# A change to a kernel

A Trainium2 kernel in raw Bass. Each change is traced through the code before it is run; then its result is given, and at the end why.

## The inputs

From the reference program:

~~~python
D_MODEL = 1024
BATCH = 1
SEQ = 256
DEPTH = 2
N_META = 16
CHUNK = 128
PAD = CHUNK - N_META
EPS = 1e-6
NEG_INF = -1e30
D_FF = 2816
FOX_HEADS = 8
FOX_DIM = 64
FOX_W = FOX_HEADS * FOX_DIM
GDN_HEADS = 4
GDN_DK = 128
GDN_DV = 128
GDN_CONV = 4
GDN_QKW = GDN_HEADS * GDN_DK
GDN_VW = GDN_HEADS * GDN_DV
GDN_QKV = 2 * GDN_QKW + GDN_VW
HYB_SIZES = (FOX_W, FOX_W, FOX_W, FOX_HEADS, GDN_QKV, GDN_HEADS, GDN_HEADS, GDN_VW)
HYB_IN = 3 * FOX_W + FOX_HEADS + GDN_QKV + 2 * GDN_HEADS + GDN_VW
MIX_W = FOX_W + GDN_VW
RWKV_HEAD = 64
RWKV_HEADS = D_MODEL // RWKV_HEAD
RWKV_DECAY_LORA = 64
RWKV_A_LORA = 64
RWKV_GATE_LORA = 160
RWKV_GN_EPS = 64e-5
_first_inputs = first_inputs
_narrow_inputs = first_inputs
ATTN_HEADS = 8
HEAD_DIM = 64
ATTN_W = ATTN_HEADS * 2 * HEAD_DIM
Q_BLOCK = 128
LRU_W = D_MODEL
LRU_BLOCKS = 8
LRU_BW = LRU_W // LRU_BLOCKS
LRU_C = 8.0
CONV_W = 4
N_BRANCH = 2
IN_COLS = 3 * ATTN_W + 2 * LRU_W + N_BRANCH * D_MODEL
PEER_HEADS = 8
N_KEYS = 128
def setup_inputs(seed=0):
    out = dict(first_inputs(seed))
    for name, value in second_inputs(seed + 1).items():
        if name != "x":
            out[name + "_2"] = value
    return out
def setup_inputs(seed=0):
    import zlib
    import numpy as np
    out = dict(_drawn_inputs(seed))
    spreads = {}
    factors = {'lambda_qk_2': 3.553,
     'subln_g_2': 29.877,
     'conv_b_2': 6.587,
     'gate_a_b_2': 23.674,
     'gate_x_b_2': 22.879}
    for name, (base, spread) in spreads.items():
        noise = np.random.default_rng([zlib.crc32(name.encode()), seed]).standard_normal(out[name].shape)
        drawn = base * np.exp(spread * noise) if base else spread * noise
        out[name] = __import__('jax').numpy.asarray(drawn.astype(out[name].dtype))
    for name, factor in factors.items():
        out[name] = (out[name] * factor).astype(out[name].dtype)
    return out
~~~

## The kernel

This version passes the check below. Parts that the changes do not touch are left out, as marked.

~~~python
import itertools
import math
from collections import namedtuple
from contextlib import ExitStack, contextmanager
import numpy as np
import concourse.bass as bass
from concourse import mybir
F32 = mybir.dt.float32
U32 = mybir.dt.uint32
ALU = mybir.AluOpType
ACT = mybir.ActivationFunctionType
AX = mybir.AxisListType.X
P = 128
D = 1024
KD = D // P
SEQ = 256
META = 16
T = SEQ + META
FF = 2816
KF = FF // P
EPS = 1e-6
FOX_H, FOX_D = 8, 64
GDN_H, GDN_D = 4, 128
CONV = 4
RWKV_H, RWKV_N = 16, 64
RWKV_PAIRS = RWKV_H // 2
GN_EPS = 64e-5
C = 64
# ... lines 29 to 34 stand in the diff
SLOT = REGION // 2
def named(**items):
    return namedtuple("Named", items)(**items)
def columns(spec):
    at, out = 0, {}
    for name, n in spec:
        out[name] = (at, n)
        at += n
    return out, at
VEC, NV = columns([
# ... lines 45 to 49 left out
CONST, NCONST = columns([
    ("ident", P), ("ones", P), ("spread_one", KD * P), ("pick_one", 2 * KD - 1),
    ("ones64", P), ("levels", LEVELS * C), ("strict", C), ("incl", C),
    ("causal", P), ("eye64", C), ("sign", 1), ("reset", TP), ("reset_all", TP), ("sel", FOX_H * P), ("sel_g64", GDN_H * C),
    ("spread_two", KD * P), ("pick_two", 4 * KD - 2),
])
NKEPT = CONST["ones64"][0]
def constant(cst, name, rows=slice(None), first=0, n=None):
    kept, early = cst
    at, wide = CONST[name]
    at, wide = at + first, wide if n is None else n
    return kept[rows, at:at + wide] if at < NKEPT else early[rows, at - NKEPT:at - NKEPT + wide]
def constants():
    c = np.zeros((P, NCONST), np.float32)
    def put(name, rows, value):
        at, n = CONST[name]
# ... lines 66 to 71 left out
    level = [(j >> (l + 1) == i >> (l + 1)) & ((i >> l) % 2 == 1) & ((j >> l) % 2 == 0) for l in range(LEVELS)]
# ... lines 73 to 86 left out
    for name, first, heads, wide, value in (("sel", ROW_F, FOX_H, P, -8.0), ("sel_g64", ROW_A, GDN_H, C, 1.0),
                                            ("sel", ROW_A, GDN_H, P, 1.0), ("sel", ROW_B, GDN_H, P, 1.0),
                                            ("spread_one", 0, KD, P, 1.0), ("spread_two", 0, 2 * KD, P // 2, 1.0)):
        at, n = CONST[name]
# ... lines 91 to 93 left out
class Steps:
    def __init__(self, eng, sem):
        self.eng, self.sem, self.n, self.calls = eng, sem, 0, 0
# ... lines 97 to 102 left out
    def loop(self, count, per):
        base, calls = self.n, self.calls
        with self.eng.Fori(0, count) as i:
            self.n = base + i * per
            yield i
        assert self.calls - calls == per, (self.calls - calls, per)
        self.n = base + count * per
@contextmanager
def phase(nc, *names, shared=(), gathers=False):
    with ExitStack() as ctx:
        sems = {n: ctx.enter_context(nc.semaphore(n)) for n in ("act_step", "dve_step", "pool_step") + names}
        with nc.Block() as block:
            yield block, named(**sems)
        if gathers:
            nc.gpsimd.dma_reset()
            nc.all_engine_barrier()
        for s in (*sems.values(), *shared):
            nc.sync.sem_clear(s)
        nc.all_engine_barrier()
class Weights:
# ... lines 123 to 125 left out
    def slot(self, region, s, wide):
        at = region * REGION + s * SLOT
        return self.ring[:, at:at + wide]
    def first(self, eng, region, tile, wide):
# ... lines 130 to 136 left out
def vec(ctx_vec, name, first=0, n=None):
    at, wide = VEC[name]
# ... lines 139 to 162 left out
        mm = pe.matmul(out[0:rows, :], pick, src[:, m, :], start=(m == 0), stop=(m == tiles - 1))
# ... lines 164 to 183 left out
def first_block(nc, a, w, x, xn, norm, late_const, cst, vcs, psum, psum_all):
    def const(name, rows=slice(None), first=0, n=None):
        return constant(cst, name, rows, first, n)
    ones, ident, ones64 = const("ones"), const("ident"), const("ones64")
# ... lines 188 to 206 left out
    def ffn(g, n, cols, gain, side_loads=()):
        wide = cols.stop - cols.start
        with nc.sbuf_tensor(f"hidden_{n}", [P, KF, wide], F32) as hid, nc.sbuf_tensor(f"gate_{n}", [P, 2, wide], F32) as gate:
# ... lines 210 to 268 left out
    def blocks(groups):
        return [(slice(q, q + C), slice(g * C, (g + 1) * C)) for g in range(groups) for q in (0, C)]
    def hold(pe, S, *waits):
        for sem, value in waits:
            pe.wait_ge(sem, value)
        pe.sem_inc(S.held, 1)
    STREAMS = 2
    def stream_columns(groups, s):
        n = groups * C // STREAMS
        return slice(s * n, (s + 1) * n)
    def solve_pe(pe, S, c, groups, b, banks_of):
        def products(s, out, left, right, done):
            first = stream_columns(groups, s).start
            for g in range(groups // STREAMS):
                for q in (slice(0, C), slice(C, P)):
                    mm = pe.matmul(out[q, g * C:(g + 1) * C], left(q, slice(first + g * C, first + (g + 1) * C)),
                                   right(q, slice(first + g * C, first + (g + 1) * C)), start=True, stop=True)
            mm.then_inc(done, 1)
        X, XT, Y = (lambda t: lambda q, sl: t[q, sl])(b.X), (lambda t: lambda q, sl: t[q, sl])(b.XT), (lambda t: lambda q, sl: t[q, sl])(b.Y)
        for s in range(STREAMS):
            hold(pe, S, (S.xt_ready, c * LEVELS * STREAMS + s + 1))
            products(s, banks_of[s][2], XT, lambda q, sl: ident[q, q], S.x_product)
        for l in range(1, LEVELS):
            for s in range(STREAMS):
                hold(pe, S, (S.x_ready, (c * (LEVELS - 1) + l - 1) * STREAMS + s + 1))
                products(s, banks_of[s][0], lambda q, sl: b.NL[q, l, sl], X, S.y_product)
            for s in range(STREAMS):
                hold(pe, S, (S.y_ready, (c * (LEVELS - 1) + l - 1) * STREAMS + s + 1), (S.xt_ready, (c * LEVELS + l - 1) * STREAMS + s + 1))
                products(s, banks_of[s][1], Y, XT, S.xt_product)
                if l < LEVELS - 1:
                    products(s, banks_of[s][2], XT, Y, S.x_product)
    def solve_act(act, S, c, groups, b, banks_of):
        for l in range(1, LEVELS):
            for s in range(STREAMS):
                act.wait_ge(S.y_product, (c * (LEVELS - 1) + l - 1) * STREAMS + s + 1)
                act.activation(b.Y[:, stream_columns(groups, s)], banks_of[s][0], ACT.Copy).then_inc(S.y_ready, 1)
    def solve_dve(dve, S, step, c, groups, b, banks_of, beside=None):
        masks = const("levels").rearrange("p (l i) -> p l i", l=LEVELS)
        n3 = b.NT.rearrange("p (g i) -> p g i", g=groups)
        def level(l):
            return dve.tensor_tensor(b.NL[:, l, :].rearrange("p (g i) -> p g i", g=groups), n3,
                                     masks[:, l, :].unsqueeze(1).to_broadcast([P, groups, C]), ALU.mult)
        step(level(0))
        eye = const("eye64").unsqueeze(1).to_broadcast([P, groups // STREAMS, C])
        for s in range(STREAMS):
            cols = stream_columns(groups, s)
            dve.tensor_tensor(b.XT[:, cols].rearrange("p (g i) -> p g i", i=C), b.NL[:, 0, cols].rearrange("p (g i) -> p g i", i=C),
                              eye, ALU.add).then_inc(S.xt_ready, 1)
        for l in range(1, LEVELS):
            last = level(l)
        if beside is not None:
            beside()
        for s in range(STREAMS):
            dve.wait_ge(S.x_product, c * (LEVELS - 1) * STREAMS + s + 1)
            dve.tensor_copy(b.X[:, stream_columns(groups, s)], banks_of[s][2]).then_inc(S.x_ready, 1)
        for l in range(1, LEVELS):
            for s in range(STREAMS):
                cols = stream_columns(groups, s)
                dve.wait_ge(S.xt_product, (c * (LEVELS - 1) + l - 1) * STREAMS + s + 1)
                if l < LEVELS - 1:
                    dve.wait_ge(S.x_product, (c * (LEVELS - 1) + l) * STREAMS + s + 1)
                    dve.wait_ge(S.x_ready, (c * (LEVELS - 1) + l - 1) * STREAMS + s + 1)
                    dve.tensor_tensor(b.X[:, cols], b.X[:, cols], banks_of[s][2], ALU.add).then_inc(S.x_ready, 1)
                dve.wait_ge(S.xt_ready, (c * LEVELS + l - 1) * STREAMS + s + 1)
                dve.tensor_tensor(b.XT[:, cols], b.XT[:, cols], banks_of[s][1], ALU.add).then_inc(S.xt_ready, 1)
        dve.wait_ge(S.xt_ready, (c + 1) * LEVELS * STREAMS)
    SOLVE = ("held", "xt_ready", "x_ready", "y_ready", "y_product", "xt_product", "x_product")
    def solver_buffers(cx, groups, name, Y, NL=None):
        n = groups * C
        sb = lambda k, shape: cx.enter_context(nc.sbuf_tensor(f"{name}_{k}", shape, F32))
        return named(NT=sb("NT", [P, n])[:, :], NL=sb("NL", [P, LEVELS, n]) if NL is None else NL[:, 0:LEVELS * n].rearrange("p (l n) -> p l n", l=LEVELS), X=sb("X", [P, n]), XT=sb("XT", [P, n]), Y=Y[:, 0:n])
    def hybrid(g):
# ... lines 341 to 343 left out
        with ExitStack() as cx:
# ... lines 345 to 439 left out
            with ExitStack() as c2:
# ... lines 441 to 523 left out
                with ExitStack() as c4:
                    sb4 = lambda n, shape: c4.enter_context(nc.sbuf_tensor(n, shape, F32))
                    BLOCKS = NC * GDN_H // 2
# ... lines 527 to 554 left out
                    with phase(nc, *SOLVE, "negated", "decay_scores", "scores", "decays", "d_exp", "turned", "turned_in", "attn_ready", "r_product", "r_ready",
# ... lines 556 to 569 left out
                                step(dve.tensor_tensor(blocks3(dmat[:, :]), blocks3(dmat[:, :]), const("incl").unsqueeze(1).to_broadcast([P, BLOCKS, C]), ALU.mult))
# ... lines 571 to 614 left out
                        def _(act):
# ... lines 616 to 621 left out
                            def take_out(c):
                                act.wait_ge(S.o_product, c + 1)
                                act.activation(ot[:, pair(c), :], psum[c % 2][:, 0:2 * P].rearrange("p (g n) -> p g n", g=2), ACT.Copy).then_inc(S.o_read, 1)
# ... lines 625 to 637 left out
                        def _(pe):
# ... lines 639 to 646 left out
                            def products(kind, right):
                                for c in range(NC):
                                    for h, g_, q in heads:
                                        mm = pe.matmul(score_block(kind, 2 * c + g_)[q, :], gk[:, h, tokens(c)], right[:, h, tokens(c)], start=True, stop=True)
                                mm.then_inc(S.scores, 1)
# ... lines 652 to 676 left out
                            for c in range(NC):
                                before = state[:, c % 2, :, :]
# ... lines 679 to 707 left out
            with ExitStack() as c6:
# ... lines 709 to 713 left out
                scores = lambda u: psum_all[:, (u % 2) * 1024:(u % 2 + 1) * 1024].rearrange("p (j k) -> p j k", j=2)
                turned = lambda j, m: psum[4][:, (2 * j + m) * P:(2 * j + m + 1) * P] if m < 2 else psum[5][:, j * P:(j + 1) * P]
                with phase(nc, "forgets", "forgets_in", "biased", "fox_scores", "added", "shifted", "exps", "probs", "turned", "turned_in", "fox_out", "fox_read") as (block, S):
# ... lines 717 to 758 left out
                    def _(dve):
                        step = Steps(dve, S.dve_step)
                        def take_out(u):
                            hp, n = units[u]
                            t0, tn = TOK_TILES[n]
                            dve.wait_ge(S.fox_out, u + 1)
                            dve.tensor_copy(mixed[:, hp, t0:t0 + tn], psum[6 + u % 2][:, 0:tn]).then_inc(S.fox_read, 1)
# ... lines 766 to 772 left out
                        for u, (hp, n) in enumerate(units):
# ... lines 774 to 780 left out
                            if u >= 2:
                                dve.wait_ge(S.turned, u - 1)
# ... lines 783 to 792 left out
                            dve.tensor_tensor(s, s, st[0:tn, 2, :].unsqueeze(2).to_broadcast(wide), ALU.mult).then_inc(S.probs, 1)
# ... lines 794 to 796 left out
                    def _(act):
# ... lines 798 to 804 left out
                        for h in range(FOX_H):
                            act.wait_ge(S.forgets, h + 1)
                            act.activation(plain[:, h, :], psum[4 + h % 4][:, 0:T], ACT.Copy).then_inc(S.forgets_in, 1)
                        for u, (hp, n) in enumerate(units):
                            t0, tn = TOK_TILES[n]
                            exps(u)
                            act.wait_ge(S.turned, u + 1)
# ... lines 812 to 814 left out
                            last = act.activation(pt[:, :, 0:min(n + 1, 2), 0:tn], both[:, :, 0:min(n + 1, 2), 0:tn], ACT.Copy) if n else \
                                act.activation(pt[0:tn, :, 0, 0:tn], both[0:tn, :, 0, 0:tn], ACT.Copy)
                            if n == 2:
                                km = TOK_TILES[2][1]
                                last = act.activation(pt[0:km, :, 2, 0:tn], psum[5][0:km, 0:2 * P].rearrange("p (j t) -> p j t", j=2)[:, :, 0:tn], ACT.Copy)
                            last.then_inc(S.turned_in, 1)
            with phase(nc, *NEXT_NORM, "tile_ready", "bank_free", shared=w.landed[(g + 1) % 2]) as (block, S):
# ... lines 822 to 826 left out
                    gemm_pe(pe, w, (g + 1) % 2, KD // 2, 2, mixed, banks[0:4], S.tile_ready, S.bank_free)
                @block.scalar
                def _(act):
                    squares_act(act, S, S.bank_free, 4, whole)
                @block.vector
# ... lines 832 to 838 stand in the diff
        k, v, gate = flat(kept.k), flat(kept.v), flat(kept.gate)
        rows = lambda t, n: t.rearrange("p (k m) -> p k m", m=n)
        return named(w1=rows(v[:, 0:512], 64), g2=v[:, 512:1536], g2b=v[0:32, 1536:2560], a1=rows(k[:, 0:512], 64),
                     w2a2=rows(k[0:64, 512:2560], D), g1=rows(gate[:, 0:KD * 160], 160))
    def rwkv(g, kept, lora):
        banks = [b[:, 0:T] for b in psum]
        MU_R, MU_W, MU_K, MU_V, MU_A, MU_G = range(6)
# ... lines 846 to 852 stand in the diff
                mix_a, mix_b = sb("mix_a", [P, KD, T], c0), sb("mix_b", [P, KD, T], c0)
                hw = bonus[0:64, 0:2, :]
                temp = norm.squares
                hg = temp[:, 0, :], temp[0:32, 1, :]
                ring = norm.sums[:, :], norm.rs[:, :]
                DECAY_OUT, RATE_OUT, GATE_IN, GATE_OUT, KK_SUM, RK_SUM, SIDE = 2, 10, 18, 20, 28, 36, 36
                side_bank = lambda n: banks[4 + n % 4]
                with phase(nc, *NORM, "mixed_w", "mixed_a", "mixed_k", "mixed_g", "mixed_v", "mixed_r", "side", "side_read", "k_ready", "k_free",
# ... lines 861 to 868 left out
                    def _(pe):
# ... lines 870 to 872 left out
                        def project(which, m, src, mixed, ready):
                            region = (g + which) % 2
                            if m % 2 == 0:
                                pe.wait_ge(w.landed[region][m // 2 % 2], 16 * (which // 2 * 2 + m // 4 + 1))
# ... lines 877 to 882 left out
                        def sum_bonus(m):
# ... lines 884 to 888 left out
                            pe.matmul(side_bank(RK_SUM + m), ones64, bonus[:, m, :], start=True, stop=True).then_inc(S.rk_sums, 1)
# ... lines 890 to 896 left out
                        for which, first in enumerate((DECAY_OUT, RATE_OUT)):
                            for m in range(KD):
                                if m == 0:
                                    pe.wait_ge(S.side_read, which + 1)
                                side_free(first + m)
                                pe.matmul(side_bank(first + m), lora.w2a2[:, which, m * P:(m + 1) * P], hw[:, which, :], start=True, stop=True).then_inc(S.side, 1)
# ... lines 903 to 1018 left out
                    def _(act):
# ... lines 1020 to 1024 left out
                        for first, to, bias in ((DECAY_OUT, cum, "w0"), (RATE_OUT, a_, "a0")):
                            for m in range(KD):
                                act.wait_ge(S.side, first + m + 1)
                                act.activation(to[:, m, 0:T], side_bank(first + m), ACT.Sigmoid, bias=vec(vcs, bias, m, 1)).then_inc(S.side_read, 1)
# ... lines 1029 to 1035 left out
                        act.activation(decay_mid[:, :, :], decay_mid[:, :, :], ACT.Exp, scale=-FALL)
                        act.activation(decay_end[:, :, :], decay_end[:, :, :], ACT.Exp, scale=-FALL)
# ... lines 1038 to 1041 left out
                        for m in range(KD):
                            act.wait_ge(S.side, GATE_OUT + m + 1)
                            act.activation(gate[:, m, :], side_bank(GATE_OUT + m), ACT.Copy).then_inc(S.side_read, 1)
                        def square_key(m):
# ... lines 1046 to 1048 left out
                            act.activation(temp[:, m % 2, :], kk[:, m, 0:T], ACT.Square).then_inc(S.kk_squares, 1)
                        square_key(0)
                        act.wait_ge(S.grown_read, KD)
                        for m in range(KD):
                            act.wait_ge(S.v_ready, m + 1)
                            act.activation(v[:, m, 0:T], banks[m % 4], ACT.Copy).then_inc(S.v_free, 1)
# ... lines 1055 to 1058 left out
                                act.wait_ge(S.kk_done, m - 1)
                            act.activation(ring[m % 2], side_bank(KK_SUM + m), ACT.Sqrt, bias=EPS).then_inc(S.kk_root, 1)
                            act.sem_inc(S.side_read, 1)
                        act.wait_ge(S.v_free, KD)
            with ExitStack() as c3:
# ... lines 1064 to 1179 stand in the diff
                with phase(nc, "sums", "centred", "y_squares", "variances", "y_root", "y_inverse", "y_spread") as (block, S):
                    @block.tensor
                    def _(pe):
                        for m in range(KD):
                            pe.matmul(tail_banks[m], ones64, yt[:, m, tail], start=True, stop=True).then_inc(S.sums, 1)
# ... lines 1185 to 1190 left out
                    def _(act):
                        act.wait_ge(S.centred, 1)
                        act.activation(sq[:, :, :], yt[:, :, tail], ACT.Square).then_inc(S.y_squares, 1)
# ... lines 1194 to 1196 left out
                    def _(dve):
                        step = Steps(dve, S.dve_step)
                        dve.wait_ge(S.sums, KD)
                        for m in range(KD):
                            last = dve.scalar_tensor_tensor(out=yt[:, m, tail], in0=tail_banks[m], scalar=-1.0 / RWKV_N, in1=yt[:, m, tail], op0=ALU.mult, op1=ALU.add)
# ... lines 1202 to 1204 left out
                        for m in range(KD):
                            dve.wait_ge(S.y_spread, m + 1)
                            last = dve.scalar_tensor_tensor(out=yt[:, m, tail], in0=yt[:, m, tail], scalar=vec(vcs, "ln_w", m, 1), in1=tail_banks[m],
# ... lines 1208 to 1214 left out
                with phase(nc, *NEXT_NORM, "tile_ready", "bank_free", shared=w.landed[(g + 3) % 2]) as (block, S):
# ... lines 1216 to 1225 left out
                    def _(dve):
                        dve.sem_inc(S.bank_free, 4)
# ... lines 1228 to 1231 left out
    with ExitStack() as late:
        kept = type(rwkv_keep)(*(late.enter_context(nc.sbuf_tensor(f"rw_{n}", shape, F32)) for n, shape in zip(rwkv_keep._fields, rwkv_keep)))
# ... lines 1234 to 1265 left out
BATCH = 4
# ... lines 1267 to 1272 left out
def constants2():
# ... lines 1274 to 1276 left out
    at, n = CONST2["alibi"]
    bias = np.where(rel[:, None, :] >= 0, -8.0 * slopes[None, :, None] * rel[:, None, :], 8 * NEG)
    c[:, at:at + n] = bias.reshape(P, n)
    at, n = CONST2["iota"]
    c[:, at:at + n] = np.arange(n)
    at, n = CONST2["alpha"]
    c[:, at:at + n] = ALPHA * np.eye(P)
    return c
def second_block(nc, a, w, h, spare, cst, psum, psum_all):
    with ExitStack() as ctx:
        vcs = ctx.enter_context(nc.sbuf_tensor("vec2_sb", [P, NV2], F32))
        cst2 = ctx.enter_context(nc.sbuf_tensor("const2_sb", [P, NCONST2], F32))
        small = ctx.enter_context(nc.sbuf_tensor("small2", [P, 8, KD], F32))
# ... lines 1290 to 1294 left out
        def const(name):
            return constant(cst, name)
        def vec2(name, first=0, n=None):
            at, wide = VEC2[name]
            return vcs[:, at + first:at + first + (wide if n is None else n)]
        ones, ident = const("ones"), const("ident")
# ... lines 1301 to 1335 left out
        with nc.Fori(0, DEPTH) as l:
            tile = {n: (lambda i, n=n: a[n][l, i]) for n in ("w_in2", "br_attn", "br_lru", "w_out2", "peer_q")}
            with ExitStack() as mixer:
# ... lines 1339 to 1347 left out
                with nc.sbuf_tensor("wv2", [P, KD, D], F32) as wv:
                    with phase(nc, "tile_ready", "bank_free", "vectors", "v_weights", "v_ready", "soft_exp", "soft_log", "lam_sums", "lam_exp",
# ... lines 1350 to 1382 left out
                        def _(dve):
# ... lines 1384 to 1391 left out
                            e, ln, u, one, q = (small[:, n, :] for n in range(5))
# ... lines 1393 to 1924 left out
    at = np.cumsum([0, 512, 512, 512, 8, 1536, 4, 4, 512])
# ... lines 1926 to 1987 left out
        xn = ctx.enter_context(nc.sbuf_tensor("xn", [P, KD, T], F32))
        kept = ctx.enter_context(nc.sbuf_tensor("cst", [P, NKEPT], F32))
        w = Weights(nc, ctx)
        psum_all = ctx.enter_context(nc.psum_tensor("psum_all", [P, 8 * 512], F32))
        psum = [psum_all[:, n * 512:(n + 1) * 512] for n in range(8)]
# ... lines 1993 to 2050 left out
~~~

## The check

Each version is built for the chip and then run in the instruction-level simulator with its race detector on. The run must end, and the outputs must be finite and agree with the reference within bounds. A version can fail by a data race, a semaphore race, a deadlock, NaN or inf, wrong values, a read of memory that it has not written, or a refusal by the build. The simulator fills memory that was never written with NaN and refuses most reads of bytes that still belong to an earlier tile.

## Change 1, to the kernel above

~~~diff
--- before.py
+++ after.py
@@ -29,6 +29,7 @@
 NC = -(-T // C)
 TP = NC * C
 LEVELS = 6
+LAST_LEVELS = (T - (NC - 1) * C - 1).bit_length()
 TOK_TILES = [(0, P), (P, P), (2 * P, T - 2 * P)]
 NEG = -1e30
 REGION = 5632
@@ -832,7 +833,7 @@
                 def _(dve):
                     dve.sem_inc(S.bank_free, 4)
                     add_back(dve, S, 1.0, banks[0:4], S.tile_ready, S.bank_free, whole, vec(vcs, "ffn_norm", KD, KD))
-    rwkv_keep = named(**{n: [P, KD, T] for n in ("gate", "bonus")}, **{n: [P, KD, TP] for n in ("r", "k", "v", "a", "kk")},
+    rwkv_keep = named(**{n: [P, KD, T] for n in ("gate", "bonus")}, **{n: [P, KD, TP] for n in ("k", "v", "a")}, kk_r=[P, 2, KD, TP],
                       decay_end=[P, KD, NC], decay_mid=[P, KD, NC])
     def lora_weights(kept):
         flat = lambda t: t[:, :, :].rearrange("p m t -> p (m t)")
@@ -846,7 +847,8 @@
         FALL = math.exp(-0.5)
         with ExitStack() as cx:
             sb = lambda n, shape, where=cx: where.enter_context(nc.sbuf_tensor(n, shape, F32))
-            gate, bonus, r, k, v, a_, kk, decay_end, decay_mid = kept
+            gate, bonus, k, v, a_, kk_r, decay_end, decay_mid = kept
+            kk, r = kk_r[:, 0, :, :], kk_r[:, 1, :, :]
             with ExitStack() as c0:
                 cum = sb("rw_cum", [P, KD, TP], c0)
                 xx = sb("xx", [P, KD, T], c0)
@@ -1064,116 +1066,251 @@
                 yt = v
                 with ExitStack() as c4:
                     G = RWKV_PAIRS
-                    arc = sb("arc", [P, G, 2 * C], c4)
-                    dup = {n: sb(f"{n}_dup", [P, G, 2, C], c4) for n in "bkv"}
-                    tok = {n: sb(f"{n}_tok", [P, G, C], c4) for n in "bkv"}
-                    rb, ak, rk = (sb(n, [P, G * C], c4) for n in ("arb_t", "aak_t", "ark_t"))
-                    rhs, U, state, scaled = (sb(n, [P, G, C], c4) for n in ("rw_rhs", "rw_u", "rw_state", "rw_scaled"))
-                    fac = sb("rw_fac", [P, 2, KD], c4)
-                    sv = solver_buffers(c4, G, "rw", xn[:, :, :].rearrange("p k t -> p (k t)"))
-                    solver_banks = [[psum[n][:, 0:G * C // STREAMS] for n in stream] for stream in ((0, 1, 2), (7, 6, 3))]
-                    pairs = [(g_, slice(q, q + C)) for g_ in range(G) for q in (0, C)]
-                    two = lambda n: psum_all[:, n * 512:(n + 2) * 512].rearrange("p (g i) -> p g i", g=G)
-                    one = lambda n: psum[n][:, :].rearrange("p (g i) -> p g i", g=G)
-                    with phase(nc, *SOLVE, "dve_held", "chunk_in", "scores", "scores_read", "turned", "turned_in", "rhs_product", "rhs_ready", "u_product",
-                               "u_ready", "y_out", "y_read", "s_product", "scaled_ready") as (block, S):
+                    n = G * C
+                    tok = {name: sb(f"{name}_tok", [P, 2, G, C], c4) for name in "bkv"}
+                    rb, ak, rk = (sb(name, [P, 2, n], c4) for name in ("arb_t", "aak_t", "ark_t"))
+                    rhs, U = (sb(name, [P, G, C], c4) for name in ("rw_rhs", "rw_u"))
+                    scaled = sb("rw_scaled", [P, 2, G, C], c4)
+                    carry = sb("rw_carry", [P, KD, NC], c4)
+                    NT, X = (sb(f"rw_{name}", [P, n], c4) for name in ("NT", "X"))
+                    NL = sb("rw_NL", [P, LEVELS - 1, n], c4)
+                    XT = sb("rw_XT", [P, 2, n], c4)
+                    Y = xn[:, :, :].rearrange("p k t -> p (k t)")[:, 0:n]
+                    tokens = lambda c: slice(c * C, (c + 1) * C)
+                    cols = [stream_columns(G, s) for s in range(STREAMS)]
+                    yx_bank, xt_bank = ([psum[i][:, 0:n // STREAMS] for i in two_banks] for two_banks in ((0, 2), (1, 3)))
+                    heads = [(g_, q) for g_ in range(G) for q in (slice(0, C), slice(C, P))]
+                    score_bank = psum_all[:, 4 * 512:6 * 512].rearrange("p (g n i) -> p g n i", g=G, n=2)
+                    bank6, bank7 = (psum[i][:, :].rearrange("p (g i) -> p g i", g=G) for i in (6, 7))
+                    turn_bank = {"b": bank6, "k": bank7, "v": bank6}
+                    depth = [LEVELS - 1] * (NC - 1) + [LAST_LEVELS - 1]
+                    before = lambda c, extra: STREAMS * sum(d + extra for d in depth[:c])
+                    x_count = lambda c, l, s: before(c, 0) + STREAMS * l + s + 1
+                    y_count = lambda c, l, s: before(c, 0) + STREAMS * (l - 1) + s + 1
+                    xt_count = lambda c, l, s: before(c, 1) + STREAMS * l + s + 1
+                    solved = lambda c: xt_count(c, depth[c], STREAMS - 1)
+                    with phase(nc, "carry_ready", "scores", "scores_read", "xt_ready", "x_ready", "y_ready", "x_product", "y_product", "xt_product", "levels_ready",
+                               "turned", "turned_in", "rhs_product", "rhs_ready", "u_product", "u_ready", "s_product", "scaled_ready", "y_out", "y_read") as (block, S):
                         @block.vector
                         def _(dve):
                             step = Steps(dve, S.dve_step)
-                            step(dve.memset(state[:, :, :], 0.0))
-                            b3 = lambda m: const(m).unsqueeze(1).to_broadcast([P, G, C])
-                            m3 = lambda t: t.rearrange("p (g i) -> p g i", i=C)
-                            def copy_doubled(at):
-                                for name, src in (("b", a_), ("k", k), ("v", v)):
-                                    for d in range(2):
-                                        dve.tensor_copy(dup[name][:, :, d, :], src[:, :, at])
-                            def copy_paired(at):
-                                dve.tensor_copy(arc[:, :, 0:C], kk[:, :, at])
-                                dve.tensor_copy(arc[:, :, C:2 * C], r[:, :, at]).then_inc(S.chunk_in, 1)
-                            def chunk(c, more):
-                                dve.tensor_copy(fac[:, 0, :], decay_mid[:, :, bass.ds(c, 1)].rearrange("p m o -> p (m o)"))
-                                step(dve.tensor_copy(fac[:, 1, :], decay_end[:, :, bass.ds(c, 1)].rearrange("p m o -> p (m o)")))
-                                dve.tensor_tensor(scaled[:, :, :], state[:, :, :], fac[:, 0, :].unsqueeze(2).to_broadcast([P, G, C]),
-                                                  ALU.mult).then_inc(S.scaled_ready, 1)
+                            blocks = lambda t: t.rearrange("p (g i) -> p g i", i=C)
+                            mask = lambda name, first=0: const(name, first=first, n=C).unsqueeze(1).to_broadcast([P, G, C])
+                            def take_b(c):
                                 dve.wait_ge(S.scores, 2 * c + 1)
-                                dve.tensor_tensor(m3(sv.NT), two(0)[:, :, 0:C], b3("strict"), ALU.mult)
-                                dve.tensor_tensor(m3(rb[:, :]), two(0)[:, :, C:2 * C], b3("incl"), ALU.mult)
+                                if c >= 2:
+                                    dve.wait_ge(S.y_out, c - 1)
+                                step(dve.tensor_tensor(blocks(NT[:, :]), score_bank[:, :, 0, :], mask("strict"), ALU.mult))
+                                dve.tensor_tensor(blocks(rb[:, c % 2, :]), score_bank[:, :, 1, :], mask("incl"), ALU.mult).then_inc(S.scores_read, 1)
+                                if c >= 2:
+                                    dve.wait_ge(S.u_product, c - 1)
+                                step(dve.tensor_tensor(blocks(XT[:, c % 2, :]), blocks(NT[:, :]), mask("levels"), ALU.mult))
+                                for s in range(STREAMS):
+                                    part = blocks(XT[:, c % 2, cols[s]])
+                                    dve.tensor_tensor(part, part, const("eye64").unsqueeze(1).to_broadcast([P, G // STREAMS, C]), ALU.add).then_inc(S.xt_ready, 1)
+                            def take_k(c):
                                 dve.wait_ge(S.scores, 2 * c + 2)
-                                dve.tensor_tensor(m3(ak[:, :]), two(2)[:, :, 0:C], b3("strict"), ALU.mult)
-                                dve.tensor_tensor(m3(rk[:, :]), two(2)[:, :, C:2 * C], b3("incl"), ALU.mult).then_inc(S.scores_read, 1)
-                                dve.wait_ge(S.scores_read, c + 1)
-                                solve_dve(dve, S, step, c, G, sv, solver_banks)
+                                dve.tensor_tensor(blocks(ak[:, c % 2, :]), score_bank[:, :, 0, :], mask("strict"), ALU.mult)
+                                dve.tensor_tensor(blocks(rk[:, c % 2, :]), score_bank[:, :, 1, :], mask("incl"), ALU.mult).then_inc(S.scores_read, 1)
+                            def level_masks(c, ls):
+                                for l in ls:
+                                    if l <= depth[c]:
+                                        if c:
+                                            dve.wait_ge(S.y_product, y_count(c - 1, l, STREAMS - 1))
+                                        dve.tensor_tensor(blocks(NL[:, l - 1, :]), blocks(NT[:, :]), mask("levels", l * C), ALU.mult).then_inc(S.levels_ready, 1)
+                            def first_x(c):
+                                for s in range(STREAMS):
+                                    dve.wait_ge(S.x_product, x_count(c, 0, s))
+                                    dve.tensor_copy(X[:, cols[s]], yx_bank[s]).then_inc(S.x_ready, 1)
+                            def level(c, l):
+                                if l > depth[c]:
+                                    return
+                                for s in range(STREAMS):
+                                    if l < depth[c]:
+                                        dve.wait_ge(S.x_product, x_count(c, l, s))
+                                        dve.wait_ge(S.x_ready, x_count(c, l - 1, s))
+                                        dve.tensor_tensor(X[:, cols[s]], X[:, cols[s]], yx_bank[s], ALU.add).then_inc(S.x_ready, 1)
+                                    dve.wait_ge(S.xt_product, y_count(c, l, s))
+                                    dve.wait_ge(S.xt_ready, xt_count(c, l - 1, s))
+                                    dve.tensor_tensor(XT[:, c % 2, cols[s]], XT[:, c % 2, cols[s]], xt_bank[s], ALU.add).then_inc(S.xt_ready, 1)
+                            def take_rhs(c):
                                 dve.wait_ge(S.rhs_product, c + 1)
-                                dve.tensor_copy(rhs[:, :, :], one(3)).then_inc(S.rhs_ready, 1)
+                                dve.tensor_copy(rhs[:, :, :], bank6).then_inc(S.rhs_ready, 1)
+                            def carry_state(c):
                                 dve.wait_ge(S.s_product, c + 1)
-                                step(dve.tensor_tensor(state[:, :, :], scaled[:, :, :], one(6), ALU.add))
-                                step(dve.tensor_tensor(state[:, :, :], state[:, :, :], fac[:, 1, :].unsqueeze(2).to_broadcast([P, G, C]), ALU.mult))
-                                dve.sem_inc(S.dve_held, 1)
-                                if more:
-                                    copy_doubled(bass.ts(c + 1, C))
-                                dve.wait_ge(S.y_out, c + 1)
-                                dve.sem_inc(S.dve_held, 1)
-                                if more:
-                                    copy_paired(bass.ts(c + 1, C))
-                                step(dve.tensor_copy(yt[:, :, bass.ts(c, C)], one(5)))
-                                dve.sem_inc(S.y_read, 1)
-                            dve.sem_inc(S.y_read, 1)
-                            copy_doubled(slice(0, C))
-                            copy_paired(slice(0, C))
-                            with step.loop(NC - 1, 5) as c:
-                                chunk(c, True)
-                            chunk(NC - 1, False)
+                                new = scaled[:, (c + 1) % 2, :, :]
+                                fall = carry[:, :, c + 1:c + 2].to_broadcast([P, G, C])
+                                if c:
+                                    step(dve.tensor_tensor(new, scaled[:, c % 2, :, :], bank6, ALU.add))
+                                    dve.tensor_tensor(new, new, fall, ALU.mult).then_inc(S.scaled_ready, 1)
+                                else:
+                                    dve.tensor_tensor(new, bank6, fall, ALU.mult).then_inc(S.scaled_ready, 1)
+                                dve.wait_ge(S.scaled_ready, c + 1)
+                            step(dve.tensor_tensor(carry[:, :, 1:NC], decay_end[:, :, 0:NC - 1], decay_mid[:, :, 1:NC], ALU.mult))
+                            take_b(0)
+                            take_k(0)
+                            level_masks(0, range(1, 4))
+                            for c in range(NC):
+                                first_x(c)
+                                level_masks(c, range(4, LEVELS))
+                                if c:
+                                    take_rhs(c - 1)
+                                level(c, 1)
+                                level(c, 2)
+                                if c:
+                                    carry_state(c - 1)
+                                level(c, 3)
+                                if c + 1 < NC:
+                                    take_b(c + 1)
+                                    level(c, 4)
+                                    take_k(c + 1)
+                                    level_masks(c + 1, range(1, 4))
+                                    level(c, 5)
+                            take_rhs(NC - 1)
+                            dve.wait_ge(S.rhs_ready, NC)
                         @block.scalar
                         def _(act):
-                            with act.Fori(0, NC) as c:
-                                for n, name in enumerate("bkv"):
-                                    act.wait_ge(S.turned, 3 * c + n + 1)
-                                    src = two(4 + 2 * (n % 2))
-                                    act.activation(tok[name][0:C, :, :], src[0:C, :, 0:C], ACT.Copy)
-                                    act.activation(tok[name][C:P, :, :], src[C:P, :, C:2 * C], ACT.Copy).then_inc(S.turned_in, 1)
-                                solve_act(act, S, c, G, sv, solver_banks)
+                            def take_y(c, l):
+                                for s in range(STREAMS):
+                                    act.wait_ge(S.y_product, y_count(c, l, s))
+                                    act.activation(Y[:, cols[s]], yx_bank[s], ACT.Copy).then_inc(S.y_ready, 1)
+                            def take_turned(c, name):
+                                act.wait_ge(S.turned, 3 * c + "bkv".index(name) + 1)
+                                act.activation(tok[name][:, c % 2, :, :], turn_bank[name], ACT.Copy).then_inc(S.turned_in, 1)
+                            def take_u(c):
                                 act.wait_ge(S.u_product, c + 1)
-                                act.activation(U[:, :, :], one(4), ACT.Copy).then_inc(S.u_ready, 1)
+                                act.activation(U[:, :, :], bank7, ACT.Copy).then_inc(S.u_ready, 1)
+                            def take_out(c):
+                                n = min(C, T - c * C)
+                                act.wait_ge(S.y_out, c + 1)
+                                act.activation(yt[:, :, c * C:c * C + n], bank7[:, :, 0:n], ACT.Copy).then_inc(S.y_read, 1)
+                            for name in "bkv":
+                                take_turned(0, name)
+                            for c in range(NC):
+                                take_y(c, 1)
+                                if c:
+                                    take_u(c - 1)
+                                take_y(c, 2)
+                                take_y(c, 3)
+                                if c:
+                                    take_out(c - 1)
+                                if c + 1 < NC:
+                                    take_y(c, 4)
+                                    take_turned(c + 1, "b")
+                                    take_y(c, 5)
+                                    take_turned(c + 1, "k")
+                                    take_turned(c + 1, "v")
+                            take_u(NC - 1)
+                            take_out(NC - 1)
+                            act.wait_ge(S.y_read, NC)
                         @block.tensor
                         def _(pe):
-                            with pe.Fori(0, NC) as c:
-                                hold(pe, S, (S.chunk_in, c + 1))
-                                for n, name in ((0, "b"), (2, "k")):
-                                    for g_, q in pairs:
-                                        mm = pe.matmul(two(n)[q, g_, :], dup[name][q, g_, 0, :], arc[q, g_, :], start=True, stop=True)
-                                    mm.then_inc(S.scores, 1)
-                                pe.wait_ge(S.y_read, c + 1)
-                                for n, name in enumerate("bkv"):
-                                    if n == 2:
-                                        pe.wait_ge(S.turned_in, 3 * c + 1)
-                                    for g_ in range(G):
-                                        mm = pe.transpose(two(4 + 2 * (n % 2))[:, g_, :], dup[name][:, g_, :, :].rearrange("p d i -> p (d i)"), ident)
-                                    mm.then_inc(S.turned, 1)
-                                hold(pe, S, (S.scores_read, c + 1))
-                                pe.wait_ge(S.turned_in, 3 * c + 2)
-                                solve_pe(pe, S, c, G, sv, solver_banks)
-                                hold(pe, S, (S.turned_in, 3 * c + 3), (S.scaled_ready, c + 1))
-                                for g_, q in pairs:
-                                    sl = slice(g_ * C, (g_ + 1) * C)
-                                    pe.matmul(one(3)[q, g_, :], arc[q, g_, 0:C], scaled[q, g_, :], start=True, stop=False)
-                                    mm = pe.matmul(one(3)[q, g_, :], ak[q, sl], tok["v"][q, g_, :], start=False, stop=True)
+                            def products(s, out, left, right, done):
+                                for g_ in range(G // STREAMS):
+                                    for q in (slice(0, C), slice(C, P)):
+                                        at = slice(cols[s].start + g_ * C, cols[s].start + (g_ + 1) * C)
+                                        mm = pe.matmul(out[q, g_ * C:(g_ + 1) * C], left(q, at), right(q, at), start=True, stop=True)
+                                mm.then_inc(done, 1)
+                            def scores(c, which, src):
+                                if c or which:
+                                    pe.wait_ge(S.scores_read, 2 * c + which)
+                                for g_, q in heads:
+                                    mm = pe.matmul(score_bank[q, g_, :, :], src[q, g_, tokens(c)], kk_r[q, :, g_, tokens(c)], start=True, stop=True)
+                                mm.then_inc(S.scores, 1)
+                            def turn(c, name):
+                                if name == "v":
+                                    pe.wait_ge(S.turned_in, 3 * c + 1)
+                                elif c >= 2:
+                                    pe.wait_ge(*{"b": (S.scaled_ready, c - 1), "k": (S.y_read, c - 1)}[name])
+                                elif c == 1:
+                                    pe.wait_ge(S.turned_in, 3)
+                                for g_, q in heads:
+                                    mm = pe.matmul(turn_bank[name][q, g_, :], {"b": a_, "k": k, "v": v}[name][q, g_, tokens(c)], ident[q, q], start=True, stop=True)
+                                mm.then_inc(S.turned, 1)
+                            def first_x(c):
+                                for s in range(STREAMS):
+                                    pe.wait_ge(S.xt_ready, xt_count(c, 0, s))
+                                    if c:
+                                        pe.wait_ge(S.y_ready, y_count(c - 1, depth[c - 1], s))
+                                    products(s, yx_bank[s], lambda q, at: XT[q, c % 2, at], lambda q, at: ident[q, q], S.x_product)
+                            def level(c, l):
+                                if l > depth[c]:
+                                    return
+                                pe.wait_ge(S.levels_ready, sum(depth[:c]) + l)
+                                for s in range(STREAMS):
+                                    pe.wait_ge(S.x_ready, x_count(c, l - 1, s))
+                                    products(s, yx_bank[s], lambda q, at: NL[q, l - 1, at], lambda q, at: X[q, at], S.y_product)
+                                for s in range(STREAMS):
+                                    pe.wait_ge(S.y_ready, y_count(c, l, s))
+                                    pe.wait_ge(S.xt_ready, xt_count(c, l - 1, s))
+                                    products(s, xt_bank[s], lambda q, at: Y[q, at], lambda q, at: XT[q, c % 2, at], S.xt_product)
+                                    if l < depth[c]:
+                                        products(s, yx_bank[s], lambda q, at: XT[q, c % 2, at], lambda q, at: Y[q, at], S.x_product)
+                            def block_of(t, c, g_, q):
+                                return t[q, c % 2, g_ * C:(g_ + 1) * C]
+                            def right_side(c):
+                                pe.wait_ge(S.turned_in, 3 * c + 3)
+                                pe.wait_ge(S.scores_read, 2 * c + 2)
+                                if c:
+                                    pe.wait_ge(S.scaled_ready, c)
+                                for g_, q in heads:
+                                    if c:
+                                        pe.matmul(bank6[q, g_, :], kk[q, g_, tokens(c)], scaled[q, c % 2, g_, :], start=True, stop=False)
+                                    mm = pe.matmul(bank6[q, g_, :], block_of(ak, c, g_, q), tok["v"][q, c % 2, g_, :], start=not c, stop=True)
                                 mm.then_inc(S.rhs_product, 1)
-                                hold(pe, S, (S.rhs_ready, c + 1), (S.xt_ready, (c + 1) * LEVELS * STREAMS))
-                                for g_, q in pairs:
-                                    mm = pe.matmul(one(4)[q, g_, :], sv.XT[q, g_ * C:(g_ + 1) * C], rhs[q, g_, :], start=True, stop=True)
+                            def unknowns(c):
+                                pe.wait_ge(S.rhs_ready, c + 1)
+                                pe.wait_ge(S.xt_ready, solved(c))
+                                if c:
+                                    pe.wait_ge(S.y_read, c)
+                                for g_, q in heads:
+                                    mm = pe.matmul(bank7[q, g_, :], block_of(XT, c, g_, q), rhs[q, g_, :], start=True, stop=True)
                                 mm.then_inc(S.u_product, 1)
-                                hold(pe, S, (S.u_ready, c + 1))
-                                for g_, q in pairs:
-                                    sl = slice(g_ * C, (g_ + 1) * C)
-                                    pe.matmul(one(6)[q, g_, :], tok["b"][q, g_, :], U[q, g_, :], start=True, stop=False)
-                                    mm = pe.matmul(one(6)[q, g_, :], tok["k"][q, g_, :], tok["v"][q, g_, :], start=False, stop=True)
+                            def new_state(c):
+                                pe.wait_ge(S.u_ready, c + 1)
+                                for g_, q in heads:
+                                    pe.matmul(bank6[q, g_, :], tok["b"][q, c % 2, g_, :], U[q, g_, :], start=True, stop=False)
+                                    mm = pe.matmul(bank6[q, g_, :], tok["k"][q, c % 2, g_, :], tok["v"][q, c % 2, g_, :], start=False, stop=True)
                                 mm.then_inc(S.s_product, 1)
-                                for g_, q in pairs:
-                                    sl = slice(g_ * C, (g_ + 1) * C)
-                                    pe.matmul(one(5)[q, g_, :], scaled[q, g_, :], arc[q, g_, C:2 * C], start=True, stop=False)
-                                    pe.matmul(one(5)[q, g_, :], U[q, g_, :], rb[q, sl], start=False, stop=False)
-                                    mm = pe.matmul(one(5)[q, g_, :], tok["v"][q, g_, :], rk[q, sl], start=False, stop=True)
+                            def out(c):
+                                n = min(C, T - c * C)
+                                pe.wait_ge(S.u_ready, c + 1)
+                                for g_, q in heads:
+                                    o = bank7[q, g_, 0:n]
+                                    if c:
+                                        pe.matmul(o, scaled[q, c % 2, g_, :], r[q, g_, c * C:c * C + n], start=True, stop=False)
+                                    pe.matmul(o, U[q, g_, :], block_of(rb, c, g_, q)[:, 0:n], start=not c, stop=False)
+                                    mm = pe.matmul(o, tok["v"][q, c % 2, g_, :], block_of(rk, c, g_, q)[:, 0:n], start=False, stop=True)
                                 mm.then_inc(S.y_out, 1)
+                            scores(0, 0, a_)
+                            turn(0, "b")
+                            turn(0, "k")
+                            scores(0, 1, k)
+                            turn(0, "v")
+                            for c in range(NC):
+                                first_x(c)
+                                if c:
+                                    right_side(c - 1)
+                                level(c, 1)
+                                if c:
+                                    unknowns(c - 1)
+                                level(c, 2)
+                                if c:
+                                    new_state(c - 1)
+                                level(c, 3)
+                                if c:
+                                    out(c - 1)
+                                if c + 1 < NC:
+                                    scores(c + 1, 0, a_)
+                                    level(c, 4)
+                                    scores(c + 1, 1, k)
+                                    turn(c + 1, "b")
+                                    level(c, 5)
+                                    turn(c + 1, "k")
+                                    turn(c + 1, "v")
+                            right_side(NC - 1)
+                            unknowns(NC - 1)
+                            out(NC - 1)
                 tail_banks = [b[:, 0:T - META] for b in psum]
                 sq = sb("rw_sq", [P, KD, T - META], c3)
                 inverse = sb("rw_inverse", [RWKV_H, T - META], c3)[:, :]
~~~

### Trace

1. The hunks in order.
 - `LAST_LEVELS = (T - (NC - 1) * C - 1).bit_length()`: T=272, C=64, NC=5, TP=320, so (272-256-1)=15 and LAST_LEVELS=4.
 - `rwkv_keep`: `r` and `kk` merge into `kk_r=[P, 2, KD, TP]`.
 - `rwkv`: unpacking changes; `kk` and `r` become views.
 - The chunk recurrence is unrolled over five chunks with no `held`, `dve_held` or `chunk_in`. There are new double buffers (`tok`, `rb`, `ak`, `rk`, `scaled`, `XT`), a new `carry`, and PSUM banks 0-3 for the solve, 4-5 for scores, 6 and 7 shared.

2. Names. `kept` is built with `type(rwkv_keep)(*...zip(_fields, shapes))`, so the order gate, bonus, k, v, a, kk_r, decay_end, decay_mid matches the unpacking. `lora_weights` uses `kept.k`, `kept.v` and `kept.gate`, which remain. `kk[:, m, 0:T]` on a view of a view is ordinary slicing. Total kept bytes are unchanged: five TP tensors before, three plus a double one now.

3. Space. Old in c4, in floats: arc 1024, dup 3×1024, tok 3×512, rb/ak/rk 1536, rhs/U/state/scaled 2048, fac 16, NT 512, NL 3072, X and XT 1024: 13840. New: tok 3×1024, rb/ak/rk 3×1024, rhs/U 1024, scaled 1024, carry 40, NT/X 1024, NL 2560, XT 1024: 12840. Usage shrinks.

4. Build operands. The score matmul moves `kk_r[q, :, g_, tokens(c)]`, shape [64,2,64], N=128, into `score_bank[q,g_,:,:]`. The view has g stride 128 over 1024 floats, so blocks 0-3 are in bank 4 and 4-7 in bank 5; each output stays within one bank. `turn` multiplies src.T by `ident[q,q]`; for q=64:128 the identity block is the correct diagonal one. `carry[:, :, c+1:c+2].to_broadcast([P,G,C])` expands a last dim of size one, with G=KD=8. `depth` is [5,5,5,5,3].

5. Padding. `kk`, `r`, `k`, `v`, `a_` at columns 272..319 were read before by `copy_doubled`/`copy_paired` over all TP, under those names. The zero-padding writers are unseen, but they write `kk`/`r` under names that still exist. With zero padding the last NT has nonzeros only in 16 positions, so levels 0-3 suffice: depth 3 means l=1..3. That agrees with LAST_LEVELS-1.

6. Does yt alias v hurt? `yt = v`; `take_out(c)` writes chunk c columns of v, last read by PE `turn(c,"v")`. `y_out` for c comes later on PE, so v's chunk c is read. The last chunk writes only 16 columns. Later `tail` reads end at T by `T - META` width.

7. Algebra of the solve. Old: X product from `XT,ident` gives X; `products(Y,XT)` updates XT and `products(XT,Y)` updates X. `Y=NL.T X`. New: the same pairs, with lhsT=XT, rhs=Y for X. X after level l must feed level l+1; `l < depth[c]` gives that. Old NL held level 0; new indexes l-1, with XT holding level 0 directly. Correct.

8. Counts. `x_count(c,l,s)`=before(c,0)+2l+s+1: per chunk depth×2 x products (first plus l=1..depth-1). For c=0: first 1,2; l=1: 3,4; ... l=4: 9,10; c=1 starts at 11. `y_count` likewise depth×2. `xt_count` has depth+1. `xt_product` is waited at `y_count`: depth×2 per chunk. These agree. For c=4, before(4,0)=40, x reach 46, y 46.

9. Does a yx bank get overwritten early? Level l: y product into bank s overwrites x product of level l-1; PE waits `x_ready` x_count(l-1). X product overwrites y in the same bank; PE waits `y_ready`. First_x(c) waits last `y_ready` of c-1. xt bank: PE waits `xt_ready` xt_count(l-1,s), meaning the previous xt product was added. At level 1 of chunk c, xt_count(c,0,s) on DVE follows the level 5 add of c-1? DVE runs `take_b(c+1)` after level 3 and before level 4 and 5, so `xt_ready` increments of chunk c+1 come in before those of levels 4 and 5 of chunk c. The semaphore is a bare count, so this needs numbers.

10. Run c=0 on DVE. xt_ready: take_b(0): 1,2. level1: 3,4; level2: 5,6; level3: 7,8. `take_b(1)` increments to 9,10. Then `level(0,4)` waits `xt_count(0,3,s)`=7, 8: passes. Its adds make 11,12; level 5 waits xt_count(0,4,0)=9, already met by take_b. Does PE `level(0,5)` wait for `xt_count(0,4,s)`=9,10? These are reached by take_b(1) rather than level 4's add. So PE's level 5 `xt_product`, reading `XT[q,0,at]`, is not held by that wait until level 4's add.

11. Is it ordered otherwise? PE at level(0,5), s=0: `S.y_ready` y_count(0,5,0)=9, from ACT after y product, after `x_ready` x_count(0,4,0)=9. On DVE in level(0,4): X add for s=0 increments x_ready to 9, then XT add for s=0 follows, behind a wait on `xt_product` 7. So x_ready 9 precedes the XT add of level 4 stream 0. PE then does y product, ACT copies, PE reads XT. 12. Stream 1 decides it. DVE order in `level(0,4)`: X add s=0 (x_ready 9), XT add s=0 (xt_ready 11), X add s=1 (x_ready 10), XT add s=1 (xt_ready 12). PE's level 5 needs x_ready 10 for the y product of s=1, then y_ready 10 from ACT, then xt_ready 10. The XT add of s=1 comes after x_ready 10's increment, and nothing PE waits for is raised by it.
 Other PE waits before the read: `scores(1,1,k)` needs scores_read 3, raised in `take_b(1)` before level 4; `turn(1,"b")` needs turned_in 3, from ACT at chunk 0; levels_ready 5 comes from `level_masks(0, range(4, LEVELS))`, also earlier. None covers it. PE reads `XT[q, 0, at]` of columns 256..511 while DVE may still be writing them.

13. The DVE's own wait has the same hole: `level(0,5)` waits xt_ready 9 and 10, already met by `take_b(1)`, so the read-modify-write of XT after level 4's write has no completion wait of its own. The Trainium skill's VectorE page says the pipeline drain does not make a same-engine read-after-write safe. The intervening waits on xt_product 9 and 10 do not depend on XT's level 4 add either. The write is short and ACT's copy lies between on PE's side, so values may still come out right in time; the order is nevertheless absent.

14. Middle chunk, c=2: before(2,1)=24; levels 1-3 end at 32; `take_b(3)` gives 33,34; PE level 5 waits xt_count(2,4,s)=33,34. The same gap repeats. Chunk 4 has no levels 4-5 and no following chunk, so it is clean. `unknowns(0)` waits solved=12, which is only level 4's second add, but `first_x(1)` before it on PE waited 13 and 14, the level 5 adds; that one closes.

15. Other shared banks. Bank 6: turned b, turned v (waits turned_in 3c+1), rhs (3c+3), state (through u_ready, after rhs_ready), then turn b of the next (scaled_ready c-1 for c≥2). These close; for c=1, `turned_in` 3 covers it, since rhs of chunk 0 comes later. Bank 7: k, u, out, k again (`y_read`, c-1); u waits y_read c, and `level(c + 1, 1)` ahead of it on PE waits `y_ready` of `take_y(c + 1, 1)`, which ACT issues after the copy of turned k. Closed.

16. No cycle appears: for chunk 0, PE scores, DVE masks, PE first_x, ACT take_y, DVE level and PE level follow each other in matching order, and `take_b(1)` waits on scores(1,0), which PE issues after level 3 with scores_read 2 already met.

17. Weighing: the build and space look sound, the algebra holds, and deadlock is absent. The missing order between DVE's level 4 XT add (stream 1) and PE's level 5 read is present on every schedule, because chunk c+1's `xt_ready` increments stand in for it. A race detector is expected to report a data race on XT; wrong values are the less likely first sign.

Verdict before the run: it fails with a data race (chance of passing: 13 in 100).

### Result

The version failed with a data race.

~~~text
RaceCondition: Single-core race (core 0)
READ(rw_XT) without proper synchronization with prior op WRITE(rw_XT) which is DVE instruction #837, but this READ is only synchronized with DVE instructions through #836.
Prior Instruction I-4964 : DVE TensorTensor wait:S[xt_ready]>=8 out=[dt.float32@rw_XT_set+256:[[1024, 128], [1, 256]]] in=[dt.float32@rw_XT_set+256:[[1024, 128], [1, 256]], dt.float32@psum_all_set+1536:[[4096, 128], [1, 256]]] op=AluOpType.add  update:S[xt_ready]++1
Current Instruction I-5835 :  PE Matmult wait:S[xt_ready]>=10 out=[dt.float32@psum_all_set+1536:[[4096, 64], [1, 64]]] in=[dt.float32@rw_XT_set+256:[[1024, 64], [1, 64]], dt.float32@xn_set+256:[[2176, 64], [1, 64]]] start_tensor_calc=True stop_tensor_calc=True tile_size=(64, 64) tile_position=(0, 0) 
~~~

## Trying a fix

Steps 10 to 12 found it. I-5835 is the PE read of `rw_XT+256`, whose `xt_ready>=10` was met by `take_b(1)`; I-4964 (DVE #837) is the stream-1 level 4 add, which raises it to 12. `xt_count` must follow DVE's issue order.

~~~diff
--- before.py
+++ after.py
@@ -1088,5 +1088,5 @@
                     x_count = lambda c, l, s: before(c, 0) + STREAMS * l + s + 1
                     y_count = lambda c, l, s: before(c, 0) + STREAMS * (l - 1) + s + 1
-                    xt_count = lambda c, l, s: before(c, 1) + STREAMS * l + s + 1
+                    xt_count = lambda c, l, s: before(c, 1) + STREAMS * (l + (l > 3) - 2 * (c > 0 and l == 0)) + s + 1
                     solved = lambda c: xt_count(c, depth[c], STREAMS - 1)
                     with phase(nc, "carry_ready", "scores", "scores_read", "xt_ready", "x_ready", "y_ready", "x_product", "y_product", "xt_product", "levels_ready",
~~~

Chunk 1's start becomes 9 and 10, levels 4 and 5 of chunk 0 become 11 to 14, and `solved(0)` is 14, `solved(4)` 56. `first_x(1)` no longer waits for the level 5 adds, but `level(1, 1)` waits `x_ready`, which DVE raises after them, before reusing `xt_bank`. All `xt_ready` increments are DVE's, in order. The main risk is another fault behind this race. Chance of passing: 85 in 100.

The patched version failed with a data race.

~~~text
PsumBankConflict: PSUM bank conflict (core 0): PE WRITE(psum_all) and the earlier Activation READ(psum_all) both use PSUM bank 6, partitions 0-31, and nothing orders them: the earlier instruction is Activation instruction #322 and engine PE is only synchronized with Activation instructions through #320. Two engines may not access one 2048-byte PSUM bank within the same 32-partition quadrant at the same time, reads included and whether or not their bytes overlap (here partitions 0-127 on Activation and 0-63 on PE): the bank is one single-ported RAM per partition and the hardware does not arbitrate. On trn2 the NEFF runs to completion and NRT reports TRAINIUM_NC_ERROR_TYPE_PSUM_COLLISION (NRT_EXEC_COMPLETED_WITH_ERR, code 1004), a colliding read can return corrupted data and a colliding Activation or DVE write is mostly dropped; measured for every pairing of a PE write, an Activation read or write and a DVE read or write in one block, clean across quadrants and across banks. Order the two with a semaphore wait, or put them on different banks. (neuron-cc's scheduler fences such pairs, i
~~~

### A second try, on top of the first

The `rw_XT` race is gone; this bank fault lay behind it, untouched by the first patch. The message, cut at its end, names ACT read #322 of bank 6, with PE synchronized only through #320. It names no tensor or chunk; the likely pair is `take_turned(c + 1, "v")` and `right_side(c)`. ACT's last instructions before the next chunk are the stream-1 copy of level 5, which `first_x(c + 1)` awaits, then turned k and turned v: a gap of two. PE issues `turn(c + 1, "v")` before `right_side(c)`, whose `turned_in` wait of `3 * c + 3` covers only chunk c, so change 1's line is short by three. The wait must reach `3 * c + 6`, except in the last chunk, which stays at 15. Bank 7's turned k has the same gap before `unknowns(c)`; this earlier wait closes both.

~~~diff
--- before.py
+++ after.py
@@ -1250,5 +1250,5 @@
                                 return t[q, c % 2, g_ * C:(g_ + 1) * C]
                             def right_side(c):
-                                pe.wait_ge(S.turned_in, 3 * c + 3)
+                                pe.wait_ge(S.turned_in, 3 * min(c + 2, NC))
                                 pe.wait_ge(S.scores_read, 2 * c + 2)
                                 if c:
~~~

The waits become 6, 9, 12, 15 and 15. The needed turns are already issued by PE, and ACT's copies of them need nothing from `right_side(c)`, so no cycle arises. `turned_in`, `scaled_ready`, `u_ready` and `y_read` order the other reuses of banks 6 and 7, and the double buffers recount cleanly. What remains is a fault in values or in left-out padding code that these races kept from showing. Chance of passing: 86 in 100.

The patched version passed the check.

The pass confirms both repairs together; the first try alone removed the `rw_XT` race. No run tested the second edit alone or used a chip. Both faults are cured; `right_side(c)` gives up overlap with the next chunk's last two turned copies. "It names no tensor" is false: it names `psum_all`. "Bank 7's turned k has the same gap" is false: `level(c + 1, 1)` waits for `take_y(c + 1, 1)`, after that copy.

## Why change 1 failed

From the code: a count names an increment only if the increments come in the order that the formula assumes. Before the change, `solve_dve` ended each chunk by waiting for all its `xt_ready` increments before the next chunk's began.

The same holds for a bank: the waits before its reuse must cover the reader's last copy out of it, directly or through the reader's order, also a copy made for a later chunk. Before, the next chunk's turns were issued only after the current chunk's right side, which had bank 3 to itself by then.

The XT ordering is missing on a chip too. The matmul also writes bank 3, which the level 4 add reads, and the Trainium skill's PSUM page says that such an overlap raises an error. The later y product and ScalarE copy may leave time enough; not run.

The trace in hindsight. Steps 10 to 12 decided the first fault and hold.

Step 15 is false for bank 6: "These close". `turned_in` 3 does cover `turn(1, "b")`, but not `right_side(0)`, which runs in the trip for chunk 1. The patched version waits for 6 there.

Step 9 is false at level 5 of chunks 0 to 3: "meaning the previous xt product was added". `take_b(c + 1)` meets that wait, as steps 10 to 12 find.

Step 13 is false for stream 0: "do not depend on XT's level 4 add either". `xt_product` 9 follows PE's wait for `x_ready` 10, raised after that stream's add.

Step 5 rested on unseen padding; the patched version's pass supports it.

To carry over. When a next chunk's work is interleaved into the current chunk, list each shared semaphore's increments in the order the engine issues them, and check that every count includes the next chunk's increments that come before the one it needs. Before each reuse of a shared PSUM bank, check that some wait, this one or an earlier one, covers the last access to it, also one made for the next chunk.
